# A change to a kernel

A Trainium2 kernel in Tile. Each change is traced through the code before it is run; then its result is given, and at the end why.

## The inputs

From the reference program:

~~~python
D_MODEL = 1024
BATCH = 1
SEQ = 256
DEPTH = 1
D_MIX = D_MODEL
ATT_WIDTH = D_MIX // 2
RET_WIDTH = D_MIX - ATT_WIDTH
ATT_HEADS = 8
ATT_KV_HEADS = 2
ATT_HEAD_DIM = ATT_WIDTH // ATT_HEADS
IDX_HEADS = 4
IDX_DIM = 64
TOPK_MAX = 256
Q_BLOCK = 128
RET_HEADS = 4
RET_HEAD_DIM = RET_WIDTH // RET_HEADS
RET_CHUNK = 128
ROPE_BASE = 10000.0
N_BUCKETS = 32
MAX_DISTANCE = 128
N_EXPERTS = 32
TOP_K = 4
D_FF = D_MODEL
SWIGLU_ALPHA = 1.702
SWIGLU_LIMIT = 7.0
MOE_BLOCK = 256
LN_EPS = 1e-5
DN_ALPHA = (2 * DEPTH) ** 0.25
DN_BETA = (8 * DEPTH) ** -0.25
IN_SPLITS = (ATT_WIDTH, ATT_KV_HEADS * ATT_HEAD_DIM, ATT_KV_HEADS * ATT_HEAD_DIM,
             IDX_HEADS * IDX_DIM, IDX_DIM, IDX_HEADS,
             RET_WIDTH, RET_WIDTH, RET_WIDTH, RET_WIDTH)
D_IN = sum(IN_SPLITS)
kernel_name = "dsa_retention_hybrid_moe_deepnorm"
_drawn_inputs = setup_inputs
def setup_inputs(seed: int = 0) -> dict:
    key = jax.random.key(seed)
    ks = jax.random.split(key, 20)
    f32 = jnp.float32
    D = D_MODEL
    nrm = lambda k, s: jax.random.normal(k, s, f32)
    col_scale = np.ones((D_IN,), np.float32)
    offs = np.concatenate([[0], np.cumsum(IN_SPLITS)])
    for j in (2, 8):
        col_scale[offs[j]:offs[j + 1]] = DN_BETA
    w_in = nrm(ks[3], (DEPTH, D, D_IN)) * D ** -0.5 * jnp.asarray(col_scale)
    return {
        "x": nrm(ks[0], (BATCH, SEQ, D)),
        "c": nrm(ks[1], (BATCH, D)),
        "rel_bias": nrm(ks[2], (N_BUCKETS, ATT_HEADS)) * 0.5,
        "w_ada": nrm(ks[4], (DEPTH, D, 6 * D)) * D ** -0.5 * 0.2,
        "b_ada": nrm(ks[5], (DEPTH, 6 * D)) * 0.01,
        "w_in": w_in,
        "ret_norm_g": 1.0 + 0.05 * nrm(ks[6], (DEPTH, RET_WIDTH)),
        "w_out": nrm(ks[7], (DEPTH, D_MIX, D)) * D_MIX ** -0.5 * DN_BETA,
        "ln1_g": 1.0 + 0.05 * nrm(ks[8], (DEPTH, D)),
        "ln1_b": 0.01 * nrm(ks[9], (DEPTH, D)),
        "w_router": nrm(ks[10], (DEPTH, D, N_EXPERTS)) * D ** -0.5,
        "b_router": 0.01 * nrm(ks[11], (DEPTH, N_EXPERTS)),
        "w_gate_up": nrm(ks[12], (DEPTH, N_EXPERTS, D, 2 * D_FF)) * D ** -0.5 * DN_BETA,
        "b_gate_up": 0.01 * nrm(ks[13], (DEPTH, N_EXPERTS, 2 * D_FF)),
        "w_down": nrm(ks[14], (DEPTH, N_EXPERTS, D_FF, D)) * D_FF ** -0.5 * DN_BETA,
        "b_down": 0.01 * nrm(ks[15], (DEPTH, N_EXPERTS, D)),
        "ln2_g": 1.0 + 0.05 * nrm(ks[16], (DEPTH, D)),
        "ln2_b": 0.01 * nrm(ks[17], (DEPTH, D)),
    }
def setup_inputs(seed=0):
    import zlib
    import numpy as np
    out = dict(_drawn_inputs(seed))
    spreads = {}
    factors = {'b_ada': 4.021,
     'ret_norm_g': 4.169,
     'ln1_b': 4.172,
     'b_router': 7.644,
     'b_gate_up': 25.749,
     'b_down': 8.0,
     'ln2_b': 5.761,
     'rel_bias': 2.757}
    for name, (base, spread) in spreads.items():
        noise = np.random.default_rng([zlib.crc32(name.encode()), seed]).standard_normal(out[name].shape)
        drawn = base * np.exp(spread * noise) if base else spread * noise
        out[name] = __import__('jax').numpy.asarray(drawn.astype(out[name].dtype))
    for name, factor in factors.items():
        out[name] = (out[name] * factor).astype(out[name].dtype)
    return out
~~~

## The kernel

This version passes the check below. Parts that the changes do not touch are left out, as marked.

~~~python
import math
from contextlib import ExitStack
import numpy as np
import concourse.bass as bass
import concourse.tile as tile
from concourse import mybir
F32 = mybir.dt.float32
F32R = mybir.dt.float32r
I32 = mybir.dt.int32
AF = mybir.ActivationFunctionType
OP = mybir.AluOpType
AX = mybir.AxisListType
SEQ, D, H = 256, 1024, 8
E, FF, CAP = 32, 1024, 64
LIMIT = CAP
NEG, PICKED, PAD = -1.0e30, -3.0e38, 3.0e38
ALPHA = 2.0 ** 0.25
EPS = 1e-5
RING = 6
DBG = None
MODS = 2
SPLIT = 192
def constants():
    f = np.float32
    i = np.arange(128)
    ident = np.eye(128, dtype=f)
    flip = ident[::-1].copy()
    below = (i[:, None] < i[None, :]).astype(f)
    acausal = np.where(i[None, :] > i[:, None], f(NEG), f(0))
    inv = (f(1.0) / (f(10000.0) ** (np.arange(0, 128, 2, dtype=f) / f(128)))).astype(f)
    ang = (np.arange(SEQ, dtype=f)[:, None] * inv[None, :]).astype(f).T
    cos = np.concatenate([np.cos(ang), np.cos(ang)]).astype(f)
    sin = np.concatenate([np.sin(ang), -np.sin(ang)]).astype(f)
    cst = np.concatenate([ident, flip, below, acausal, cos, sin], 1)
    u = 255 - np.arange(384)
    n = np.maximum(u, 0)
    nf = np.maximum(n, 1).astype(f)
    large = 16 + (np.log(nf / f(16)) / f(math.log(8.0)) * f(16)).astype(np.int32)
    bucket = np.where(n < 16, n, np.minimum(large, 31))
    hot = np.zeros((33, 384), f)
    hot[bucket, np.arange(384)] = 1
    hot[:, u < 0] = 0
    hot[32, u < 0] = 1
    lg = np.log(1.0 - 2.0 ** (-5.0 - np.arange(4)))
    dec = np.zeros((1, 4 * 384))
    for h in range(4):
        dec[0, h * 384:h * 384 + 256] = np.exp(lg[h] * np.arange(256)) * 128 ** -0.5
        dec[0, h * 384 + 256:(h + 1) * 384] = np.exp(-lg[h] * i)
    return {"cst": cst.astype(f), "hot": hot, "dec": dec.astype(f)}
def layer(ctx, tc, t, out):
    nc = tc.nc
    V, A, G, T = nc.vector, nc.scalar, nc.gpsimd, nc.tensor
    keep = ctx.enter_context(tc.tile_pool(name="keep", bufs=1))
    ring = ctx.enter_context(tc.tile_pool(name="ring", bufs=RING))
    psum = ctx.enter_context(tc.tile_pool(name="psum", bufs=2, space=bass.MemoryType.PSUM))
    dram = ctx.enter_context(tc.tile_pool(name="dram", bufs=1, space=bass.MemoryType.DRAM))
    pre = ExitStack()
    wk = pre.enter_context(tc.tile_pool(name="wk", bufs=1))
    def dbg(name, ap):
        if DBG is not None and name in DBG:
            nc.gpsimd.dma_start(out=DBG[name], in_=ap)
    def ps(tag, shape=(128, 512), name=None):
        return psum.tile(list(shape), F32, name=name or "ps_" + tag, tag=tag, bufs=4 if tag == "g" else 2)
    def mm(o, l, r, start=True, stop=True):
        T.matmul(o, l, r, start=start, stop=stop)
    def sb(name, *shape, pool=None, dt=F32, bufs=1, tag=None):
        return (pool or wk).tile(list(shape), dt, name=name, tag=tag or name, bufs=bufs)
    load = nc.sync.dma_start
    small = A.dma_start
    def spare(name, i, dt=F32):
        return ring.tile([128, 2048], dt, name=name, tag=f"x{i}", bufs=1)
    def rtile():
        return ring.tile([128, 2048], F32, name="w", tag="w", bufs=RING)
    scr7 = spare("scr7", 7).rearrange("p (i c) -> p i c", i=4)
    scr8, scr9, scr10 = spare("scr8", 8), spare("scr9", 9), spare("scr10", 10)
    scr6 = spare("scr6", 6)
    ident = sb("ident", 128, 128, pool=keep)
    small(out=ident, in_=t["cst"][:, 0:128])
    c8 = sb("c8", 8, 128)
    small(out=c8, in_=t["c"].rearrange("o (k p) -> (o k) p", p=128))
# ... lines 81 to 87 left out
    slots = sb("slots", 128, CAP, pool=keep)
    G.iota(slots, pattern=[[1, CAP]], base=1, channel_multiplier=0, allow_small_or_imprecise_dtypes=True)
    if LIMIT < CAP:
        G.memset(slots[:, LIMIT:], -1.0)
# ... lines 92 to 95 left out
    pc = ps("t")
    T.transpose(pc[:, 0:8], sg, ident[0:8, 0:8])
    cT = sb("cT", 128, 8, 32)
    V.tensor_copy(cT, pc[:, 0:8, None].to_broadcast([128, 8, 32]))
    mods, b_ada = {}, {}
    def mod_bias(part):
        b_ada[part] = sb("b_ada", 128, 512)
        G.memset(b_ada[part], 0.0)
        small(out=b_ada[part][0:128:32], in_=t["b_ada"][0, part * 2048:(part + 1) * 2048].rearrange("(a b) -> a b", b=512))
    def mod_step(part, k):
        if k == 0:
            mods[part] = ps("s", name="pm")
        pm = mods[part]
        w = rtile()
        load(out=w, in_=t["w_ada"][0, k * 128:(k + 1) * 128, part * 2048:(part + 1) * 2048])
        for j in range(4):
            mm(pm[32 * j:32 * j + 32], cT[:, k], w[:, j * 512:(j + 1) * 512], k == 0, k == 7)
    def mod_row(part):
        row = sb("modrow", 128, 512, pool=keep)
        V.tensor_add(row, mods[part], b_ada[part])
        return row
    def mod_cols(row, lo, n):
        pt = ps("t", (128, 4, 128), name="pmt")
        for b in range(4):
            T.transpose(pt[:, b], row[:, b * 128:(b + 1) * 128], ident)
        col = sb(f"mc{lo}{n}", 128, n, 4, bufs=2)
        V.tensor_copy(col, pt.rearrange("p b (j q) -> p j b q", q=32)[:, lo:lo + n, :, 0])
        return col
    def bcast_row(dst, row, j, add):
        pb = ps("t", name="pb")
        mm(pb, ident[:, 32 * j:32 * j + 1].to_broadcast([128, 128]), row)
        V.tensor_scalar(dst, pb, add, None, op0=OP.add)
    mod_bias(0)
# ... lines 129 to 132 left out
    fd = dram.tile([8, 384], F32, name="fd")
    nc.gpsimd.dma_start(out=fd, in_=f8)
    hank = sb("hank", 128, H, 256, tag="k8a")
    fap = fd[:]
    nc.gpsimd.dma_start(out=hank, in_=bass.AP(tensor=fap.tensor, offset=fap.offset, ap=[[1, 128], [384, H], [1, 256]]))
    dec = scr9[0:1, 0:1536]
    small(out=dec, in_=t["dec"])
# ... lines 140 to 156 left out
    pb = ps("t")
    T.transpose(pb[:, 0:16], ln8, ident[0:16, 0:16])
    A.activation(lnc, pb[:, 0:16], AF.Copy)
    cst = sb("cst", 128, 896)
# ... lines 161 to 171 left out
    for b in range(8):
        if b % 2 == 0:
            xT.append(ps("g", (128, 2, 256), name="xT"))
        for s in range(2):
            T.transpose(xT[b // 2][:, b % 2, s * 128:(s + 1) * 128], xn[s][:, b * 128:(b + 1) * 128], ident)
    bias = sb("bias", 128, H, 256, pool=keep, tag="nn")
    for h in range(0, H, 2):
        pb = ps("t", (128, 2, 256), name="pbias")
        mm(pb, flip, hank[:, h:h + 2])
        A.activation(bias[:, h:h + 2], pb, AF.Copy)
    row = mod_row(0)
    ca = mod_cols(row, 0, 4)
    sha = ca[:, 0:2].rearrange("p a b -> p (a b)")
    sc1 = sb("sc1", 128, 8)
    V.tensor_scalar(sc1, ca[:, 2:4].rearrange("p a b -> p (a b)"), 1.0, None, op0=OP.add)
    hh = spare("hh", 0, F32R).rearrange("p (k t) -> p k t", k=8)
    hl = spare("hl", 1, F32R).rearrange("p (k t) -> p k t", k=8)
    for b in range(8):
        src = xT[b // 2][:, b % 2]
        if b % 2 == 0:
            f2 = sb("hfull", 128, 2, 256, bufs=2, tag="zT")
        f = f2[:, b % 2]
        A.activation(f, src, AF.Identity, bias=sha[:, b:b + 1], scale=sc1[:, b:b + 1])
        V.tensor_copy(hh[:, b], f)
        V.tensor_sub(hl[:, b], f, hh[:, b].bitcast(F32))
    queue = [(p, k) for p in (1, 2) for k in range(8)]
    def mod_next(n=1):
        for p, k in queue[:n]:
            mod_step(p, k)
        del queue[:n]
    nsplit = [0]
    def split(w, views):
        i = nsplit[0]
        nsplit[0] += 1
        hi = spare("whi", 2 + 2 * (i % 2), F32R)
        lo = spare("wlo", 3 + 2 * (i % 2), F32R)
        for src, dst in views:
            A.activation(dst(hi), src, AF.Copy)
            (G if i % 4 == 3 and i < 13 else V).tensor_tensor(dst(lo), src, dst(hi).bitcast(F32), op=OP.subtract)
        return hi, lo
    def w_in(c0, n):
        w = rtile()
        wv = w[:, 0:8 * n].rearrange("p (k c) -> p k c", k=8)
        load(out=wv, in_=t["w_in"][0, :, c0:c0 + n].rearrange("(k p) c -> p k c", p=128))
        hi, lo = split(w, [(w[:, 0:8 * n], lambda d: d[:, 0:8 * n])])
        return [d[:, 0:8 * n].rearrange("p (k c) -> p k c", k=8) for d in (hi, lo)]
    def w_in_q(r):
        w = rtile()
        wv = w.rearrange("p (k g c) -> p k g c", k=8, g=2)
        for g in range(2):
            load(out=wv[:, :, g], in_=t["w_in"][0, :, 256 * g + 64 * r:256 * g + 64 * r + 128]
                 .rearrange("(k p) c -> p k c", p=128))
        hi, lo = split(w, [(wv[:, :, :, 64 * b:64 * b + 64],
                            lambda d, b=b: d.rearrange("p (b k g c) -> p b k g c", b=2, k=8, g=2)[:, b])
                           for b in range(2)])
        return [d.rearrange("p (b k c) -> p b k c", b=2, k=8) for d in (hi, lo)]
    def proj_t(po, w, c0, m):
        hi, lo = w
        for k in range(8):
            mm(po, hi[:, k, c0:c0 + m], hh[:, k], k == 0, False)
            mm(po, hi[:, k, c0:c0 + m], hl[:, k], False, False)
        for k in range(8):
            mm(po, lo[:, k, c0:c0 + m], hh[:, k], False, k == 7)
    def proj_n(po, w, s):
        hi, lo = w
        ss = slice(s * 128, (s + 1) * 128)
        for k in range(8):
            mm(po, hh[:, k, ss], hi[:, k], k == 0, False)
            mm(po, hl[:, k, ss], hi[:, k], False, False)
        for k in range(8):
            mm(po, hh[:, k, ss], lo[:, k], False, k == 7)
    w = w_in(1024, 68)
    pk = ps("g")
# ... lines 245 to 258 left out
    for s in range(2):
        T.transpose(pw[:, 4 * s:4 * s + 4], wiT[:, s * 128:(s + 1) * 128], ident[0:4, 0:4])
    wi = sb("wi", 128, 8)
    V.tensor_scalar(wi, pw[:, 0:8], 0.0625, None, op0=OP.mult)
    score = []
    for s in range(2):
# ... lines 265 to 286 left out
        V.tensor_scalar(sc, sc, PICKED, NEG, op0=OP.not_equal, op1=OP.mult)
    qaT = sb("qaT", 128, 4, 256, tag="k4a")
    for r in range(0, 4, 2):
        hi, lo = w_in_q(r)
# ... lines 291 to 309 left out
        for b2 in range(2):
# ... lines 311 to 323 left out
    def softmax(s, r):
        n = 128 * (s + 1)
        for g in range(2):
# ... lines 327 to 345 left out
            for b in range(2):
                for k in range(s + 1):
                    T.transpose(pp[:, b, k * 128:(k + 1) * 128], lg[:, b, k * 128:(k + 1) * 128], ident)
            c0 = 0 if s == 0 else 128
            A.activation(pt_[g][:, r:r + 2, c0:c0 + n], pp[:, :, 0:n], AF.Copy)
    qrT = rotary(rot[:, 0], 1092, 0)
# ... lines 352 to 376 left out
    for r in range(0, 4, 2):
        po = ps("g", (128, 2, 256), name="po")
        for b in range(2):
            for g in range(2):
                o = po[64 * g:64 * g + 64, b]
                mm(o, va[:, 0, 64 * g:64 * g + 64], pt_[g][:, r + b, 0:256], True, False)
                mm(o[:, 128:256], va[:, 1, 64 * g:64 * g + 64], pt_[g][:, r + b, 256:384], False, True)
        pos.append(po)
    at = scr9[:, 0:1536].rearrange("p (h c) -> p h c", h=4)
# ... lines 386 to 395 left out
    def cat(k, src):
        A.activation(ch[:, k:k + 2], src, AF.Copy)
        V.tensor_sub(cl[:, k:k + 2], src, ch[:, k:k + 2].bitcast(F32))
# ... lines 399 to 401 left out
    for s in range(2):
        po = ps("g", (128, 4, 128), name="po")
        for h in range(4):
            mm(po[:, h], at[:, h, s * 128:(s + 1) * 128], vr[:, 0, h * 128:(h + 1) * 128], True, s == 0)
            if s:
                mm(po[:, h], at[:, h, 256:384], vr[:, 1, h * 128:(h + 1) * 128], False, True)
        st = sb("st", 128, 4, 6, bufs=2)
        mv = sb("mv", 128, 4, 2, bufs=2)
        for h in range(4):
            V.bn_stats(st[:, h], po[:, h])
            V.bn_aggr(mv[:, h], st[:, h])
        sd = sb("sd", 128, 4, bufs=2)
        A.activation(sd, mv[:, :, 1], AF.Sqrt, bias=epsc)
        V.reciprocal(sd, sd)
        for h in range(4):
            V.tensor_scalar(rn[:, s, h * 128:(h + 1) * 128], po[:, h], mv[:, h, 0:1], sd[:, h:h + 1],
                            op0=OP.subtract, op1=OP.mult)
        V.tensor_mul(rn[:, s], rn[:, s], gr[:, s])
    nn = sb("nn", 128, 2, D, pool=keep, tag="nn")
# ... lines 421 to 433 left out
    for r in range(0, 4, 2):
        w = rtile()
        wv = w.rearrange("p (b c) -> p b c", b=2)
        for g in range(2):
# ... lines 438 to 440 left out
    for h in range(0, 4, 2):
        w = rtile()
        load(out=w.rearrange("p (b c) -> p b c", b=2), in_=t["w_out"][0, 512 + 128 * h:512 + 128 * (h + 2), :]
             .rearrange("(b p) c -> p b c", p=128))
# ... lines 445 to 461 left out
    w_ha = sb("w_ha", 128, 8, E)
    V.tensor_tensor(w_ha, w_rt, ha[:, :, None].to_broadcast([128, 8, E]), op=OP.mult)
    def out_proj(ks, s, j):
        ss, js = slice(s * 128, (s + 1) * 128), slice(j * 512, (j + 1) * 512)
        for k in ks:
            hi, lo = [d.rearrange("p (b c) -> p b c", b=2)[:, k % 2, js] for d in wos[k // 2]]
            mm(pz[s][j], ch[:, k, ss], hi, k == 0, False)
            mm(pz[s][j], cl[:, k, ss], hi, False, False)
            mm(pz[s][j], ch[:, k, ss], lo, False, k == 7)
    def out_all(k2):
        for s in range(2):
            for j in range(2):
                out_proj((2 * k2, 2 * k2 + 1), s, j)
    def split_wo(k2):
        wos.append(split(wo[k2], [(wo[k2], lambda d: d)]))
    pz = [[ps("g", name="pz") for _ in range(2)] for _ in range(2)]
    wos = []
# ... lines 479 to 481 left out
    for h in (0, 2):
        pp = ps("t", (128, 2, 256), name="pp")
        for b in range(2):
            for s in range(2):
                T.transpose(pp[:, b, s * 128:(s + 1) * 128], rn[:, s, (h + b) * 128:(h + b + 1) * 128], ident)
        cat(4 + h, pp)
    split_wo(2)
# ... lines 489 to 493 left out
    w_hb = sb("w_hb", 128, 8, E)
    V.tensor_tensor(w_hb, w_rt, hb[:, :, None].to_broadcast([128, 8, E]), op=OP.mult)
    V.tensor_reduce(part[:, 1], w_hb.rearrange("p k e -> p e k"), axis=AX.X, op=OP.add)
    pw = ps("s", (128, 2, 256), name="pw")
    mm(pw[:, 0, 0:E], ones, part[:, 0])
    mm(pw[:, 1, 0:E], ones, part[:, 1], True, False)
    mm(pw[:, 1, 0:E], ones[0:1, :], b_rt, False, True)
    sums = sb("sums", 128, 2, E)
    A.activation(sums, pw[:, :, 0:E], AF.Copy)
# ... lines 503 to 507 left out
    for s in range(2):
        st = sb("lst", 128, 2, 6, bufs=2)
        pr = ps("s")
        z = nn[:, s]
        for j in range(2):
            js = slice(j * 512, (j + 1) * 512)
            out_proj((6, 7), s, j)
            V.tensor_mul(z[:, js], pz[s][j], ga[:, js])
            V.scalar_tensor_tensor(z[:, js], xn[s][:, js], ALPHA, z[:, js], op0=OP.mult, op1=OP.add)
            pn = ps("t", (128, 4, 128), name="pn")
            for b in range(4):
                T.transpose(pn[:, b], z[:, j * 512 + b * 128:j * 512 + (b + 1) * 128], ident)
            zT = sb("zT", 128, 4, 128, bufs=2)
            A.activation(zT, pn, AF.Copy)
            V.bn_stats(st[:, j], z[:, js])
            for b in range(4):
                k = 4 * j + b
                mm(pr[:, 0:E], zT[:, b], w_ha[:, k], k == 0, k == 7)
        mv = sb("lmv", 128, 2, bufs=2)
        V.bn_aggr(mv, st)
        sd = sb("lsd", 128, 2, bufs=2)
        A.activation(sd[:, 0:1], mv[:, 1:2], AF.Sqrt, bias=epsc)
        V.reciprocal(sd[:, 0:1], sd[:, 0:1])
        V.tensor_scalar(sd[:, 1:2], mv[:, 0:1], -1.0, None, op0=OP.mult)
        lraw = sb("lraw", 128, E, bufs=2)
        V.scalar_tensor_tensor(lraw, sums[:, 0], sd[:, 1:2], pr[:, 0:E], op0=OP.mult, op1=OP.add)
        V.scalar_tensor_tensor(lgt[:, s, 4:36], lraw, sd[:, 0:1], sums[:, 1], op0=OP.mult, op1=OP.add)
        V.max(top[:, s], lgt[:, s])
        V.match_replace(rest[:, s], top[:, s], lgt[:, s], PICKED)
        V.tensor_scalar(msk[:, s], rest[:, s, 4:36], PICKED, None, op0=OP.is_equal)
        V.tensor_mul(sd[:, 1:2], sd[:, 0:1], sd[:, 1:2])
        A.activation(z, z, AF.Identity, bias=sd[:, 1:2], scale=sd[:, 0:1])
    dbg("nn", nn)
    prk = ps("s", (128, 2, 256), name="prk")
    mm(prk[:, 0, 0:E], below, msk[:, 0])
    mm(prk[:, 1, 0:E], ones, msk[:, 0], True, False)
    mm(prk[:, 1, 0:E], below, msk[:, 1], False, True)
    rk = sb("rk", 128, 2, E, pool=keep)
    V.scalar_tensor_tensor(rk, prk[:, :, 0:E], 1.0, msk, op0=OP.add, op1=OP.mult)
    gate = sb("gate", 128, 2, E, pool=keep)
    def finish_routing():
        nv0 = sb("nv0", 128, 2, pool=keep)
        den = sb("den", 128, 2, pool=keep)
        V.tensor_scalar(nv0, top[:, :, 4], -1.0, None, op0=OP.mult)
        for s in range(2):
            A.activation(gate[:, s], lgt[:, s, 4:36], AF.Exp, bias=nv0[:, s:s + 1], scale=1.0)
            V.scalar_tensor_tensor(gate[:, s], gate[:, s], 1.0, msk[:, s], op0=OP.mult, op1=OP.mult,
                                   accum_out=den[:, s:s + 1])
        V.reciprocal(den, den)
        for s in range(2):
            V.tensor_scalar(gate[:, s], gate[:, s], den[:, s:s + 1], None, op0=OP.mult)
        V.scalar_tensor_tensor(late, rk, float(LIMIT) + 0.5, gate, op0=OP.is_gt, op1=OP.mult)
        nc.gpsimd.dma_start(out=late_d.rearrange("(s p) e -> p s e", p=128), in_=late)
        most = sb("most", 128, 1, pool=keep)
        V.tensor_reduce(most, rk, axis=AX.XY, op=OP.max)
        pm = ps("s")
        T.transpose(pm[0:1, 0:128], most, ident)
        V.tensor_reduce(most[0:1], pm[0:1, 0:128], axis=AX.X, op=OP.max)
        V.tensor_scalar(over, most[0:1], float(LIMIT) + 0.5, None, op0=OP.is_gt)
    late = sb("late", 128, 2, E, pool=keep)
    late_d = dram.tile([256, E], F32, name="late_d")
    over = sb("over", 1, 1, pool=keep, dt=I32)
    gf = sb("gf", 128, D, pool=keep)
    pre.close()
    mk = ctx.enter_context(tc.tile_pool(name="mk", bufs=2))
    acc = mk.tile([128, 2, D], F32, name="acc", bufs=1)
    def half_row(r, i, j, scale):
        pb = ps("s", name="pb")
        mm(pb, ident[64:72, 64 + 2 * i + j:65 + 2 * i + j].to_broadcast([8, 128]), rows_[64:72])
        A.activation(r[:, j * 512:(j + 1) * 512], pb, AF.Copy, scale=scale)
    def rows(i, scale):
        r = mk.tile([128, D], F32, name="lnrow", tag="y", bufs=3)
        for j in range(2):
            half_row(r, i, j, scale)
        return r
    def residual():
        g, b = rows(0, ALPHA), rows(1, ALPHA)
        for s in range(2):
            G.tensor_mul(acc[:, s], nn[:, s], g)
            G.tensor_add(acc[:, s], acc[:, s], b)
    nslot = [0]
    def slot():
        i = nslot[0] % (RING + 11)
        nslot[0] += 1
        return rtile() if i < RING else spare("w", (0, 1, 8, 7, 9, 6, 10, 2, 3, 4, 5)[i - RING])
    def load_up(e):
        ws = []
        for k in range(8):
            w = slot()
            load(out=w, in_=t["w_gate_up"][0, e, k * 128:(k + 1) * 128, :])
            ws.append(w)
        return ws
    def load_down(e):
        ws = []
        for i in range(4):
            w = slot().rearrange("p (j c) -> p j c", j=2)
            load(out=w, in_=down_rows(e, i))
            ws.append(w)
        return ws
    def load_down_last(e):
        ws = [slot().rearrange("p (j c) -> p j c", j=2) for _ in range(4)]
        for c in range(2):
            cs = slice(c * 512, (c + 1) * 512)
            for i in range(4):
                for js in ((slice(0, 1), slice(1, 2)) if c == 1 and i == 3 else (slice(0, 2),)):
                    load(out=ws[i][:, js, cs], in_=down_rows(e, i)[:, js, cs])
        return ws
    def down_rows(e, i):
        return t["w_down"][0, e, i * 256:(i + 1) * 256, :].rearrange("(p j) c -> p j c", j=2)
    def dispatch(pair):
        e = 2 * pair
        oh = mk.tile([128, 2, 2, CAP], F32, name="oh")
# ... lines 620 to 622 left out
        xe = mk.tile([128, 8, 128], F32, name="xe")
        for b4 in range(0, 8, 4):
# ... lines 625 to 630 left out
            for b in range(4):
                i = b4 + b
                if b % 2 == 0:
                    V.tensor_scalar(xe[:, i], pg[:, b], ha[:, i:i + 1], hb[:, i:i + 1], op0=OP.mult, op1=OP.add)
                else:
                    A.activation(xe[:, i], pg[:, b], AF.Identity, bias=hb[:, i:i + 1], scale=ha[:, i:i + 1])
        return xe, oh
    def weigh(pair, oh):
        e = 2 * pair
        for s in range(2):
            V.tensor_tensor(oh[:, s], oh[:, s], gate[:, s, e:e + 2, None].to_broadcast([128, 2, CAP]), op=OP.mult)
        po = ps("t", name="pohT")
        for s in range(2):
            T.transpose(po[:, s * 128:(s + 1) * 128], oh[:, s].rearrange("p e c -> p (e c)"), ident)
        ohT = mk.tile([128, 256], F32, name="ohT")
        A.activation(ohT, po[:, 0:256], AF.Copy)
        return ohT
    def swiglu(act, pg, pu):
        g = mk.tile([128, 512], F32, name="sw_g")
        s = mk.tile([128, 512], F32, name="sw_s", bufs=1)
        u = mk.tile([128, 512], F32, name="sw_u")
        V.tensor_scalar(g, pg, 7.0, None, op0=OP.min)
        A.activation(s, g, AF.Sigmoid, scale=1.702)
        V.tensor_scalar(u, pu, 7.0, -7.0, op0=OP.min, op1=OP.max)
        V.tensor_mul(g, g, s)
        V.scalar_tensor_tensor(act, u, 1.0, g, op0=OP.add, op1=OP.mult)
    def up(e, xe, ws, between=()):
        pg, pu = ps("g", name="pgate"), ps("g", name="pup")
        x0 = (e % 2) * CAP
        for q, p_ in ((0, pg), (2, pu)):
            for c in range(2):
                r = 4 * e + q + c
                mm(p_[64 * c:64 * c + 64], ident[:, r:r + 1].to_broadcast([128, CAP]), b_gu, True, False)
        for k in range(8):
            w = ws[k]
            for q, p_ in ((0, pg), (2, pu)):
                for c in range(2):
                    mm(p_[64 * c:64 * c + 64], xe[:, k, x0:x0 + CAP], w[:, (q + c) * 512:(q + c + 1) * 512],
                       False, k == 7)
            if k in between:
                between[k]()
        act = mk.tile([128, 512], F32, name="act")
        swiglu(act, pg, pu)
        return act
    def act_t(act, aT):
        pa = ps("t", (128, 4, 128), name="pact")
        for i in range(2):
            for j in range(2):
                T.transpose(pa[:, 2 * i + j], act[:, 256 * i + j:256 * i + j + 255:2], ident)
        A.activation(aT, pa, AF.Copy)
        return aT
    def down_bias(py, e):
        for c in range(2):
            r = 2 * e + c
            mm(py[64 * c:64 * c + 64], ident[0:64, r:r + 1].to_broadcast([64, CAP]), b_dn, True, False)
    def down_part(py, aT, w, i):
        for j in range(2):
            a = aT[:, 2 * (i % 2) + j, 64 * (i // 2):64 * (i // 2) + 64]
            for c in range(2):
                mm(py[64 * c:64 * c + 64], a, w[:, j, c * 512:(c + 1) * 512], False, i == 3 and j == 1)
    def down_out(py, e, y):
        o = (e % 2) * CAP
        for c in range(2):
            V.tensor_mul(y[o:o + CAP, c], py[64 * c:64 * c + 64], gf[64 * c:64 * c + 64, c * 512:(c + 1) * 512])
    def down(e, act, y, ws):
        aT = act_t(act, mk.tile([128, 4, 128], F32, name="aT"))
        py = ps("s", name="py")
        down_bias(py, e)
        for i in range(4):
            down_part(py, aT, ws[i], i)
        down_out(py, e, y)
    def scatter(y, ohT):
        for s in range(2):
            for c in range(2):
                p_ = ps("s", name="psc")
                mm(p_, ohT[:, s * 128:(s + 1) * 128], y[:, c])
                o = acc[:, s, c * 512:(c + 1) * 512]
                V.tensor_add(o, o, p_)
    def overflow():
        with tc.For_i(0, E) as e:
            bgd = rows_[96:102]
            nc.sync.dma_start(out=bgd[0:4], in_=t["b_gate_up"][0, bass.ds(e, 1), :].rearrange("e (a b) -> (e a) b", b=512))
            nc.sync.dma_start(out=bgd[4:6], in_=t["b_down"][0, bass.ds(e, 1), :].rearrange("e (a b) -> (e a) b", b=512))
            gc = mk.tile([128, 2], F32, name="ov_gc", bufs=1)
            nc.sync.dma_start(out=gc, in_=late_d.rearrange("(s p) e -> p s e", p=128)[:, :, bass.ds(e, 1)]
                              .rearrange("p s e -> p (s e)"))
            for s in range(2):
                h2T = mk.tile([128, 8, 128], F32, name="h2T", tag="y", bufs=3)
                wt = spare("w", 9).rearrange("p (h c) -> p h c", h=2)
                for b4 in range(0, 8, 4):
                    pn = ps("t", (128, 4, 128), name="pn")
                    for b in range(4):
                        i = b4 + b
                        T.transpose(pn[:, b], nn[:, s, i * 128:(i + 1) * 128], ident)
                        V.tensor_scalar(h2T[:, i], pn[:, b], ha[:, i:i + 1], hb[:, i:i + 1], op0=OP.mult, op1=OP.add)
                p4 = [ps("g", name="ov_p") for _ in range(4)]
                for k in range(8):
                    for h in range(2):
                        w = wt[:, h]
                        nc.sync.dma_start(out=w, in_=t["w_gate_up"][0, bass.ds(e, 1), k * 128:(k + 1) * 128,
                                                                    h * 1024:(h + 1) * 1024].rearrange("e p c -> p (e c)"))
                        for q in range(2):
                            mm(p4[2 * h + q], h2T[:, k], w[:, q * 512:(q + 1) * 512], k == 0, False)
                for q in range(4):
                    mm(p4[q], ident[96:102, 96 + q:97 + q].to_broadcast([6, 128]), bgd, False, True)
                act = mk.tile([128, 2, 512], F32, name="ov_act", tag="y", bufs=3)
                aTs = mk.tile([128, 2, 4, 128], F32, name="ov_aT", tag="y", bufs=3)
                for c in range(2):
                    swiglu(act[:, c], p4[c], p4[2 + c])
                    act_t(act[:, c], aTs[:, c])
                py = [ps("s", name="py") for _ in range(2)]
                for i in range(4):
                    for j in range(2):
                        w = wt[:, j]
                        nc.sync.dma_start(out=w, in_=t["w_down"][0, bass.ds(e, 1), i * 256:(i + 1) * 256, :]
                                          .rearrange("e (p j) c -> p (e j) c", j=2)[:, j])
                        for c in range(2):
                            mm(py[c], aTs[:, i // 2, 2 * (i % 2) + j], w[:, c * 512:(c + 1) * 512],
                               i == 0 and j == 0, False)
                for c in range(2):
                    mm(py[c], ident[96:102, 100 + c:101 + c].to_broadcast([6, 128]), bgd, False, True)
                    tm = mk.tile([128, 512], F32, name="sw_g")
                    V.tensor_mul(tm, py[c], gf[:, c * 512:(c + 1) * 512])
                    o = acc[:, s, c * 512:(c + 1) * 512]
                    V.scalar_tensor_tensor(o, tm, gc[:, s:s + 1], o, op0=OP.mult, op1=OP.add)
    xe, oh = dispatch(0)
    for j in range(2):
        bcast_row(gf[:, j * 512:(j + 1) * 512], rowc, 2 + j, 1.0)
    finish_routing()
    ohT = weigh(0, oh)
    acts, ys = {}, {}
    for e in range(E - 1):
        wu = load_up(e)
        wd = load_down(e - 1) if e else None
        if e % 2 == 0:
            y = mk.tile([128, 2, 512], F32, name="y", bufs=3) if e < E - 2 else None
        acts[e] = up(e, xe, wu), y, ohT
        if e == 0:
            residual()
        if e % 2 == 1:
            xe, oh = dispatch(e // 2 + 1)
            ohT = weigh(e // 2 + 1, oh)
        if e:
            a, yp, op = acts.pop(e - 1)
            down(e - 1, a, yp, wd)
            if e % 2 == 0:
                scatter(yp, op)
    wu = load_up(E - 1)
    wd = load_down(E - 2)
    wl = load_down_last(E - 1)
    act, _, ohT = acts.pop(E - 2)
    r = nc.values_load(over[0:1, 0:1], min_val=0, max_val=1)
    with tc.If(r > 0):
        overflow()
    ctx.enter_context(tc.manual_schedule())
    st = [mk.tile([128, 2, 6], F32, name="fst") for _ in range(2)]
    mv = mk.tile([128, 2, 2], F32, name="fmv")
    sd = mk.tile([128, 2, 2], F32, name="fsd")
    qs = [slice(64 * q, 64 * q + 64) for q in range(2)]
    halves = [slice(0, 512), slice(512, 1024)]
    def quarter(c, q):
        return slice(c * 512 + q * 256, c * 512 + q * 256 + 256)
    def last_bias(c):
        py = ps("s", name="py")
        row = 2 * (E - 1) + c
        for q in range(2):
            mm(py[qs[q], 0:256], ident[0:64, row:row + 1].to_broadcast([64, CAP]), b_dn[:, quarter(0, q)], True, False)
        return py
    def last_part(c, i):
        for j in range(2):
            for q in range(2):
                mm(pl[c][qs[q], 0:256], aT[1][:, 2 * (i % 2) + j, 64 * (i // 2):64 * (i // 2) + 64],
                   wl[i][:, j, quarter(c, q)], False, i == 3 and j == 1)
    def last_out(c):
        for q in range(2):
            V.tensor_mul(y[CAP:, c, quarter(0, q)], pl[c][qs[q], 0:256], gf[qs[q], quarter(c, q)])
    p1 = [[None] * 2, [None] * 2]
    def x1_acc(s, c):
        p1[s][c] = ps("g", name="p1")
        mm(p1[s][c], ident, acc[:, s, halves[c]], True, False)
    def x1_scatter(s, c):
        mm(p1[s][c], ohT[:, s * 128:(s + 1) * 128], y[:, c], False, True)
        V.bn_stats(st[s][:, c], p1[s][c])
    def norm(s, c, lo=0, hi=512):
        o, cs = acc[:, s, c * 512 + lo:c * 512 + hi], slice(c * 512 + lo, c * 512 + hi)
        V.scalar_tensor_tensor(o, p1[s][c][:, lo:hi], mv[:, s, 0:1], g2[:, cs], op0=OP.subtract, op1=OP.mult)
        V.scalar_tensor_tensor(o, o, sd[:, s, 0:1], b2[:, cs], op0=OP.mult, op1=OP.add)
    def norm_pool(s, c, lo=0, hi=512):
        o, cs = acc[:, s, c * 512 + lo:c * 512 + hi], slice(c * 512 + lo, c * 512 + hi)
        A.activation(o, p1[s][c][:, lo:hi], AF.Identity, bias=sd[:, s, 1:2], scale=sd[:, s, 0:1])
        G.tensor_mul(o, o, g2[:, cs])
        G.tensor_add(o, o, b2[:, cs])
    def spread(s):
        V.reciprocal(sd[:, s, 0:1], sd[:, s, 0:1])
        V.scalar_tensor_tensor(sd[:, s, 1:2], mv[:, s, 0:1], -1.0, sd[:, s, 0:1], op0=OP.mult, op1=OP.mult)
    def store(s, c, queue):
        queue.dma_start(out=out[0, s * 128:(s + 1) * 128, halves[c]], in_=acc[:, s, halves[c]])
    y = mk.tile([128, 2, 512], F32, name="y", bufs=3)
    g2, b2 = [mk.tile([128, D], F32, name="lnrow", tag="y", bufs=3) for _ in range(2)]
    aT = [mk.tile([128, 4, 128], F32, name="aT") for _ in range(2)]
    act_t(act, aT[0])
    act = up(E - 1, xe, wu, {1: lambda: half_row(g2, 2, 0, 1.0), 2: lambda: half_row(g2, 2, 1, 1.0),
                             3: lambda: half_row(b2, 3, 0, 1.0), 4: lambda: half_row(b2, 3, 1, 1.0),
                             5: lambda: x1_acc(0, 1), 6: lambda: x1_acc(1, 1)})
    py = ps("s", name="py")
    down_bias(py, E - 2)
    for i in range(4):
        down_part(py, aT[0], wd[i], i)
        if i == 0:
            act_t(act, aT[1])
        elif i < 3:
            x1_acc(i - 1, 0)
    down_out(py, E - 2, y)
    pl = [last_bias(0)]
    for i in range(4):
        last_part(0, i)
        if i == 2:
            pl.append(last_bias(1))
    last_out(0)
    last_part(1, 0)
    for s in range(2):
        x1_scatter(s, 0)
        last_part(1, 1 + s)
    last_part(1, 3)
    last_out(1)
    x1_scatter(0, 1)
    V.bn_aggr(mv[:, 0], st[0])
    A.activation(sd[:, 0, 0:1], mv[:, 0, 1:2], AF.Sqrt, bias=epsc)
    x1_scatter(1, 1)
    spread(0)
    norm_pool(0, 0)
    V.bn_aggr(mv[:, 1], st[1])
    A.activation(sd[:, 1, 0:1], mv[:, 1, 1:2], AF.Sqrt, bias=epsc)
    norm(0, 1)
    store(0, 1, nc.sync)
    spread(1)
    norm_pool(1, 0, 0, SPLIT)
    norm(1, 0, SPLIT)
    norm(1, 1)
    store(0, 0, nc.scalar)
    store(1, 0, nc.scalar)
    store(1, 1, nc.sync)
_INS = ["x", "c", "rel_bias", "w_ada", "b_ada", "w_in", "ret_norm_g", "w_out", "ln1_g", "ln1_b", "w_router",
        "b_router", "w_gate_up", "b_gate_up", "w_down", "b_down", "ln2_g", "ln2_b"]
def kernel(**inputs):
    import concourse.bacc as bacc
    from concourse.bass_utils import run_bass_kernel_spmd
    nc = bacc.Bacc("TRN2", target_bir_lowering=False, num_devices=1)
    arrays = {f"in_{n}": np.ascontiguousarray(inputs[n]) for n in _INS}
    arrays.update({f"in_{n}": a for n, a in constants().items()})
    aps = {n[3:]: nc.dram_tensor(n, a.shape, mybir.dt.from_np(a.dtype), kind="ExternalInput").ap()
           for n, a in arrays.items()}
    out = nc.dram_tensor("out_0", (1, SEQ, D), F32, kind="ExternalOutput").ap()
    with tile.TileContext(nc) as tc:
        with ExitStack() as ctx:
            layer(ctx, tc, aps, out)
    r = run_bass_kernel_spmd(nc, [arrays], core_ids=[0])
    return r.results[0]["out_0"]
~~~

## The check

Each version is built for the chip and then run in the instruction-level simulator with its race detector on. The run must end, and the outputs must be finite and agree with the reference within bounds. A version can fail by a data race, a semaphore race, a deadlock, NaN or inf, wrong values, a read of memory that it has not written, or a refusal by the build. The simulator fills memory that was never written with NaN and refuses most reads of bytes that still belong to an earlier tile. Tile gives a tile its slot at its first write; tiles of one tag take their slots in the order in which the code first writes them, while other ready work may be reordered; a deadlock over slots is found when the kernel is built.

## Change 1, to the kernel above

~~~diff
--- before.py
+++ after.py
@@ -20,6 +20,8 @@
 DBG = None
 MODS = 2
 SPLIT = 192
+ROUNDS = 20
+OVT = 9
 def constants():
     f = np.float32
     i = np.arange(128)
@@ -587,9 +589,14 @@
             G.tensor_add(acc[:, s], acc[:, s], b)
     nslot = [0]
     def slot():
-        i = nslot[0] % (RING + 11)
+        i = nslot[0]
         nslot[0] += 1
-        return rtile() if i < RING else spare("w", (0, 1, 8, 7, 9, 6, 10, 2, 3, 4, 5)[i - RING])
+        order = ("w",) * RING + (0, 1, 8, 7, 9, 6, 10, 2, 3, 4, 5)
+        if i < ROUNDS * len(order):
+            x = order[i % len(order)]
+        else:
+            x = [x for x in order if x != 10][(i - ROUNDS * len(order)) % (len(order) - 1)]
+        return rtile() if x == "w" else spare("w", x)
     def load_up(e):
         ws = []
         for k in range(8):
@@ -654,7 +661,7 @@
         V.tensor_scalar(u, pu, 7.0, -7.0, op0=OP.min, op1=OP.max)
         V.tensor_mul(g, g, s)
         V.scalar_tensor_tensor(act, u, 1.0, g, op0=OP.add, op1=OP.mult)
-    def up(e, xe, ws, between=()):
+    def up(e, xe, ws):
         pg, pu = ps("g", name="pgate"), ps("g", name="pup")
         x0 = (e % 2) * CAP
         for q, p_ in ((0, pg), (2, pu)):
@@ -667,8 +674,6 @@
                 for c in range(2):
                     mm(p_[64 * c:64 * c + 64], xe[:, k, x0:x0 + CAP], w[:, (q + c) * 512:(q + c + 1) * 512],
                        False, k == 7)
-            if k in between:
-                between[k]()
         act = mk.tile([128, 512], F32, name="act")
         swiglu(act, pg, pu)
         return act
@@ -716,7 +721,7 @@
                               .rearrange("p s e -> p (s e)"))
             for s in range(2):
                 h2T = mk.tile([128, 8, 128], F32, name="h2T", tag="y", bufs=3)
-                wt = spare("w", 9).rearrange("p (h c) -> p h c", h=2)
+                wt = spare("w", OVT).rearrange("p (h c) -> p h c", h=2)
                 for b4 in range(0, 8, 4):
                     pn = ps("t", (128, 4, 128), name="pn")
                     for b in range(4):
@@ -760,6 +765,11 @@
     ohT = weigh(0, oh)
     acts, ys = {}, {}
     for e in range(E - 1):
+        if e == E - 4:
+            ln2 = spare("ln2", 10).rearrange("p (i c) -> p i c", i=2)
+            g2, b2 = ln2[:, 0], ln2[:, 1]
+            for i in range(4):
+                half_row(ln2[:, i // 2], 2 + i // 2, i % 2, 1.0)
         wu = load_up(e)
         wd = load_down(e - 1) if e else None
         if e % 2 == 0:
@@ -804,20 +814,27 @@
     def last_out(c):
         for q in range(2):
             V.tensor_mul(y[CAP:, c, quarter(0, q)], pl[c][qs[q], 0:256], gf[qs[q], quarter(c, q)])
-    p1 = [[None] * 2, [None] * 2]
-    def x1_acc(s, c):
-        p1[s][c] = ps("g", name="p1")
-        mm(p1[s][c], ident, acc[:, s, halves[c]], True, False)
+    p1 = [None, None]
+    def x1(s, c):
+        return p1[s] if c else acc[:, s, halves[0]]
+    def x1_acc(s):
+        p1[s] = ps("g", name="p1")
+        mm(p1[s], ident, acc[:, s, halves[1]], True, False)
     def x1_scatter(s, c):
-        mm(p1[s][c], ohT[:, s * 128:(s + 1) * 128], y[:, c], False, True)
-        V.bn_stats(st[s][:, c], p1[s][c])
+        if c:
+            mm(p1[s], ohT[:, s * 128:(s + 1) * 128], y[:, 1], False, True)
+        else:
+            p0 = ps("g", name="p0")
+            mm(p0, ohT[:, s * 128:(s + 1) * 128], y[:, 0])
+            V.tensor_add(x1(s, 0), x1(s, 0), p0)
+        V.bn_stats(st[s][:, c], x1(s, c))
     def norm(s, c, lo=0, hi=512):
         o, cs = acc[:, s, c * 512 + lo:c * 512 + hi], slice(c * 512 + lo, c * 512 + hi)
-        V.scalar_tensor_tensor(o, p1[s][c][:, lo:hi], mv[:, s, 0:1], g2[:, cs], op0=OP.subtract, op1=OP.mult)
+        V.scalar_tensor_tensor(o, x1(s, c)[:, lo:hi], mv[:, s, 0:1], g2[:, cs], op0=OP.subtract, op1=OP.mult)
         V.scalar_tensor_tensor(o, o, sd[:, s, 0:1], b2[:, cs], op0=OP.mult, op1=OP.add)
     def norm_pool(s, c, lo=0, hi=512):
         o, cs = acc[:, s, c * 512 + lo:c * 512 + hi], slice(c * 512 + lo, c * 512 + hi)
-        A.activation(o, p1[s][c][:, lo:hi], AF.Identity, bias=sd[:, s, 1:2], scale=sd[:, s, 0:1])
+        A.activation(o, x1(s, c)[:, lo:hi], AF.Identity, bias=sd[:, s, 1:2], scale=sd[:, s, 0:1])
         G.tensor_mul(o, o, g2[:, cs])
         G.tensor_add(o, o, b2[:, cs])
     def spread(s):
@@ -826,12 +843,9 @@
     def store(s, c, queue):
         queue.dma_start(out=out[0, s * 128:(s + 1) * 128, halves[c]], in_=acc[:, s, halves[c]])
     y = mk.tile([128, 2, 512], F32, name="y", bufs=3)
-    g2, b2 = [mk.tile([128, D], F32, name="lnrow", tag="y", bufs=3) for _ in range(2)]
     aT = [mk.tile([128, 4, 128], F32, name="aT") for _ in range(2)]
     act_t(act, aT[0])
-    act = up(E - 1, xe, wu, {1: lambda: half_row(g2, 2, 0, 1.0), 2: lambda: half_row(g2, 2, 1, 1.0),
-                             3: lambda: half_row(b2, 3, 0, 1.0), 4: lambda: half_row(b2, 3, 1, 1.0),
-                             5: lambda: x1_acc(0, 1), 6: lambda: x1_acc(1, 1)})
+    act = up(E - 1, xe, wu)
     py = ps("s", name="py")
     down_bias(py, E - 2)
     for i in range(4):
@@ -839,7 +853,7 @@
         if i == 0:
             act_t(act, aT[1])
         elif i < 3:
-            x1_acc(i - 1, 0)
+            x1_acc(i - 1)
     down_out(py, E - 2, y)
     pl = [last_bias(0)]
     for i in range(4):
@@ -865,11 +879,11 @@
     store(0, 1, nc.sync)
     spread(1)
     norm_pool(1, 0, 0, SPLIT)
-    norm(1, 0, SPLIT)
     norm(1, 1)
     store(0, 0, nc.scalar)
+    store(1, 1, nc.sync)
+    norm(1, 0, SPLIT)
     store(1, 0, nc.scalar)
-    store(1, 1, nc.sync)
 _INS = ["x", "c", "rel_bias", "w_ada", "b_ada", "w_in", "ret_norm_g", "w_out", "ln1_g", "ln1_b", "w_router",
         "b_router", "w_gate_up", "b_gate_up", "w_down", "b_down", "ln2_g", "ln2_b"]
 def kernel(**inputs):
~~~

### Trace

1. The hunks, in diff order.
- `ROUNDS = 20`, `OVT = 9`: constants for slot numbering and for the overflow buffer.
- `slot()`: 17-entry `order` (six `w`, then x0,x1,x8,x7,x9,x6,x10,x2,x3,x4,x5). From i = 340 on, a 16-entry cycle without x10.
- `up`: the `between` argument and its calls are removed.
- `overflow`: `spare("w", OVT)`, still tag x9.
- Loop, at `e == E - 4`: a tile `ln2` on tag x10 (bufs=1), written by four `half_row` calls through PSUM tag s. `g2`, `b2` are its halves.
- Tail: `p1` holds one bank per s; c = 0 is added into `acc` in SBUF through a temporary `p0` (tag g).
- `norm` and `norm_pool` read `x1(s, c)`.
- The two `lnrow` tiles of tag y are removed. `up(E - 1, xe, wu)` and `x1_acc(i - 1)` match the new signatures.
- The last norms and stores are reordered.

2. Slot numbers. `load_up` takes 8, `load_down` takes 4. Trip e=0 uses 0..7. Trip e=1 uses 8..15 for up(1) and 16..19 for down(0). A later trip e starts at 8 + 12(e-1): e=14 starts at 164, e=28 at 332, e=30 at 356. After the loop, `load_up(31)` takes 368..375, `load_down(30)` 376..379, `load_down_last(31)` 380..383. The total is 384.

3. Who uses x10 last in the 17-entry rounds? x10 has index 12 (six `w` at 0..5, then x0=6, x1=7, x8=8, x7=9, x9=10, x6=11, x10=12). The final full round starts at 19*17 = 323, so the last x10 slot is i = 335. This passes `i < ROUNDS * len(order)`, since 335 < 340.

4. Does 335 come before or after `ln2`? `ln2` is made and written at the top of trip e=28, with nslot at 332. Then `wu = load_up(e)` takes 332..339: index 9 is x7, 10 is x9, 11 is x6, and 335 (k = 3) is x10. The weight tile for k = 3 of expert 28 is therefore a second tile on x10, first written after `ln2`.

5. Can that load get the slot? Tag x10 has bufs=1, and first writes of one tag follow code order. `ln2` is written first, by `A.activation(r[:, ...], pb, AF.Copy, scale=scale)`. It frees the slot only after its last reader, in the tail: `norm` and `norm_pool` with `g2[:, cs]` and `b2[:, cs]`. The load of ws[3] waits for those.

6. Do those readers depend on ws[3]? In `up(28)`, k = 3 multiplies by `w[:, ...]` from ws[3] into `pg` and `pu`. These give act, then `down(28)`, then `scatter` into `acc`. The tail's `x1_acc` reads `acc`, and the norms read p1 or acc and mv. So load ws[3] waits for the norms, and the norms wait for ws[3]: a closed cycle. No reordering opens it, because the data path itself passes through both. The six `w` buffers do not help either, as 335 names x10 explicitly.

7. Could `ln2` be released earlier, with `g2` and `b2` being re-created? The diff deletes the tail line `g2, b2 = [mk.tile(...)...]`, so the tail closures read the `ln2` halves. The long life stands.

8. Second place: the overflow buffer. In the 16-entry cycle the index is (i-340)%16, and x9 keeps index 10. At the end the pending slots are 368..383, sixteen in a row, so they cover every entry of the cycle. x9 falls at 340+42 = 382, which is `wl[2]`. In the passing code 368..383 have indices 11..16 and 0..9 of 17, leaving index 10 (x9) free, which is why overflow used x9. Now `wt = spare("w", OVT)` is traced after `wl[2]` is written, and `wl[2]` is read only by `last_part(0, 2)` and `last_part(1, 2)` in the tail.

9. Does that close a cycle too? The `If` is traced always, whatever `over` holds, and is scheduled as a unit. Its `wt` DMA needs x9 released by the tail's `last_part` reads. Those reads need `aT[1]` from `up(31)` and feed the norms. The tail's `x1_acc` reads `acc`, which overflow writes through `V.scalar_tensor_tensor(o, tm, gc..., o, ...)`. In the code order of the manually scheduled tail, `last_part(0, 0)` also stands behind both `x1_acc` on TensorE. So the wait for x9 cannot be met. This is a separate cycle, independent of the value of ROUNDS.

10. PSUM tag g, four banks. Tail order is pgate, pup, p1[0], p1[1], then p0 for s=0 and s=1. p0 takes the banks of pgate and pup, released by `swiglu` before `act` exists. Fewer banks are needed than the former six tiles. Closed.

11. PSUM tag s, two banks. `half_row` at e=28 takes pb four times, each released by its activation. In the tail, py, pl[0], pl[1] are in order: pl[1] waits for py, freed by `down_out`, which precedes it. Closed.

12. Operands. `V.tensor_add(x1(s, 0), x1(s, 0), p0)` has one PSUM input, which VectorE allows. `mm(p0, ...)` uses start and stop both true, so it overwrites. `norm_pool` keeps GpSimd on `acc`, `g2`, `b2`, all in SBUF; its rule against PSUM holds. In-place `norm` over acc reads and writes the same elements.

13. Values. c = 0 is acc + scatter, the same sum as before. `bn_stats` reads `acc` after the add. `rows_[64:72]` supplies rows 2 and 3 as before; the overflow writes to `rows_[96:102]` touch other partitions. `up` needs no `between`, as no caller passes it.

14. Reordered tail. `norm(1, 1)` works on acc's c=1 half and `store(1, 1)` reads it afterwards. `norm(1, 0, SPLIT)` writes 192..511 before `store(1, 0)`, while `norm_pool` wrote 0..191. Both stores follow their writers. Closed. The omitted lines of `dispatch` do not bear on tags x9 or x10 as far as the printed code shows, but they are unseen.

15. Weighing. First met is the x10 cycle: `ln2` is live to the end while slot 335, loaded after it in the same trip, needs the same single buffer. It holds on every schedule. The x9 cycle through `wl[2]` and the overflow block is a second, later one. Both are cycles over slots, which are found when the kernel is built. The arithmetic in the rest of the change appears sound. The forecast is a deadlock.

Verdict before the run: it deadlocks (chance of passing: 2 in 100).

### Result

The version deadlocked.

~~~text
DeadlockException: Deadlock detected!
Tile pgate_5506 (needed by I-5508, InstMatmult from kernel.py::67) is waiting for a slot of tag 'g' of pool 'psum' (bufs=4); all of that tag's slots are held by pgate_5259, pgate_5370, pup_5260, pup_5371.
Tile w_5240 (needed by I-5241, InstDMACopy from kernel.py::604) is waiting for a slot of tag 'x10' of pool 'ring' (bufs=1); all of that tag's slots are held by ln2_5221.
Tile w_5362 (needed by I-5363, InstDMACopy from kernel.py::611) is waiting for a slot of tag 'x2' of pool 'ring' (bufs=1); all of that tag's slots are held by w_5242.
Tile w_5364 (needed by I-5365, InstDMACopy from kernel.py::611) is waiting for a slot of tag 'x3' of pool 'ring' (bufs=1); all of that tag's slots are held by w_5244.
Tile w_5366 (needed by I-5367, InstDMACopy from kernel.py::611) is waiting for a slot of tag 'x4' of pool 'ring' (bufs=1); all of that tag's slots are held by w_5246.
Tile w_5368 (needed by I-5369, InstDMACopy from kernel.py::611) is waiting for a slot of tag 'x5' of pool 'ring' (bufs=1); all of that tag's slots are held by w_5248.
Tile w_5601 (needed by I-5602, InstDMACopy from kernel.py::604) is waiting for a slot of tag 'w' (without tag= or offset=, a tile's tag is its name) of pool 'ring' (bufs=6); all of that tag's slots are held by w_5482, w_5484, w_5486, w_5488, w_5490, w_5492.
Tile w_5613 (needed by I-5614, InstDMACopy from kernel.py::611) is waiting for a slot of tag 'x0' of pool 'ring' (bufs=1); all of that tag's slots are held by w_5494.
Tile w_5615 (needed by I-5616, InstDMACopy from kernel.py::611) is waiting for a slot of tag 'x1' of pool 'ring' (bufs=1); all of that tag's slots are held by w_5496.
Tile w_5617 (needed by I-5621, InstDMACopy from kernel.py::620) is waiting for a slot of tag 'x8' of pool 'ring' (bufs=1); all of that tag's slots are held by w_5498.
[cut]
~~~

## Trying a fix

Step 6 found it: w_5240 is slot 335, stuck on x10 behind ln2_5221. The x2 to x5 lines are slots 352 to 355 behind 336 to 339. Step 8's x9 conflict lies outside the cut message. ROUNDS must retire x10 sooner; overflow needs storage outside the full ring.

~~~diff
--- before.py
+++ after.py
@@ -21,6 +21,5 @@
 MODS = 2
 SPLIT = 192
-ROUNDS = 20
-OVT = 9
+ROUNDS = 19
 def constants():
     f = np.float32
@@ -722,5 +721,4 @@
             for s in range(2):
                 h2T = mk.tile([128, 8, 128], F32, name="h2T", tag="y", bufs=3)
-                wt = spare("w", OVT).rearrange("p (h c) -> p h c", h=2)
                 for b4 in range(0, 8, 4):
                     pn = ps("t", (128, 4, 128), name="pn")
@@ -732,5 +730,5 @@
                 for k in range(8):
                     for h in range(2):
-                        w = wt[:, h]
+                        w = mk.tile([128, 1024], F32, name="ov_w", tag="y", bufs=3)
                         nc.sync.dma_start(out=w, in_=t["w_gate_up"][0, bass.ds(e, 1), k * 128:(k + 1) * 128,
                                                                     h * 1024:(h + 1) * 1024].rearrange("e p c -> p (e c)"))
@@ -747,5 +745,5 @@
                 for i in range(4):
                     for j in range(2):
-                        w = wt[:, j]
+                        w = mk.tile([128, 1024], F32, name="ov_w", tag="y", bufs=3)
                         nc.sync.dma_start(out=w, in_=t["w_down"][0, bass.ds(e, 1), i * 256:(i + 1) * 256, :]
                                           .rearrange("e (p j) c -> p (e j) c", j=2)[:, j])
~~~

With 19 rounds the last x10 weight is slot 318, read before `ln2`; slots from 323 on skip x10. Slots 368 to 383 still hold all sixteen ring entries, but overflow now rotates weights through tag y. Its peaks are h2T plus two weights, then act, aTs and one weight: three buffers of the same 4 KiB, no added space. The risk is slot rotation inside the loop, where each tile is consumed before the iteration ends, so it weighs little. Chance of passing: 87 in 100.

The patched version passed the check.

The run confirms that the patched build is scheduled without a deadlock and passes; it was not run on a chip. The patch cures the fault. It keeps the early `ln2`, and gives up the separate `x9` buffer, so overflow weights share tag `y` with `h2T`, `ov_act` and `ov_aT`. No run tested either hunk alone. The printed result does not show whether `over` was 1, so it does not show that the new weight tiles of `overflow` were executed as well as scheduled. Another place would be `ln2` written after the `If`, with `OVT = 10`; that was not run.

## Why change 1 failed

The rule comes from the message and the stated slot rules: with `bufs=1`, a later tile of the tag waits for the last reader of the earlier one, so when a tile lives into the tail, nothing that its tail readers depend on may need a later tile of its tag. Before the change `x10` held only weights in the expert loop, each read in its turn, and the last sixteen slots skipped `x9`, which left it to `overflow`. With the shorter rotation they cover every entry, which closes the second cycle, that of steps 8 and 9.

On a chip. The build stops while the instructions are being ordered, so no program exists and nothing reaches a chip.

The trace in hindsight. The forecast was right, by the right cause. Steps 3 to 6 decided it. Step 9 is false in "independent of the value of ROUNDS": with 19, 20 or 21 the last sixteen slots cover `x9`, but with 22 the skip starts at 374, so 368..373 take entries 11..16, 374..383 take entries 0..9, and `x9` stays free. Its cycle for 20 follows from the code but is not in the printed part of the message. The patched version does not have it, since the overflow weights left `x9`. Step 10's "Fewer banks are needed" is to be read as banks needed at once: the changed tail still writes six tiles of tag `g` (`pgate`, `pup`, two `p1`, two `p0`), but the two `p0` live shorter than the `p1` tiles they replace. Step 14 leaves the omitted lines of `dispatch` unseen, and no finding rests on them.

To carry over. When a long-lived tile takes over one buffer of a rotating set, compute the rotation index of every slot handed out after its first write, within the same trip too. Recount which buffer the last trips leave free whenever the cycle length changes.
